# A change to a kernel

A Trainium2 kernel in raw Bass. Each change is traced through the code before it is run; then its result is given, and at the end why.

## The inputs

From the reference program:

~~~python
D_MODEL = 1024
BATCH = 1
SEQ = 512
DEPTH = 1
DEC_BATCH = 1
DEC_SEQ = 512
PAST_LEN = 128
RET_HEADS = 4
RET_DK = 128
RET_DV = 256
RET_CHUNK = 128
ATT_GROUPS = ((128, 1), (512, 4), (2048, 16))
ATT_HEADS_PER_GROUP = 8
ATT_HEADS = ATT_HEADS_PER_GROUP * len(ATT_GROUPS)
ATT_DH = 64
N_EXPERTS = 16
EC_CAPACITY_FACTOR = 2
EXPERT_HIDDEN = 2048
ROPE_THETA = 10000.0
EPS = 1e-6
N_BRANCHES = 2
RQ = RET_HEADS * RET_DK
RV = RET_HEADS * RET_DV
AQ = ATT_HEADS * ATT_DH
A_OUT = ATT_HEADS_PER_GROUP * ATT_DH
IN_COLS = 2 * RQ + 2 * RV + 3 * AQ + N_BRANCHES * D_MODEL
kernel_name = "hybrid_retention_dilated_attn_ec_moe_encoder"
_drawn_inputs = setup_inputs
def setup_inputs(seed: int = 0) -> dict:
    key = jax.random.key(seed)
    ks = jax.random.split(key, 20)
    f32 = jnp.float32
    def nrm(k, shape, scale):
        return jax.random.normal(k, shape, f32) * scale
    base_decay = jnp.log(1.0 - 2.0 ** (-5.0 - jnp.arange(RET_HEADS, dtype=f32)))
    return {
        "x_prompt": nrm(ks[0], (BATCH, SEQ, D_MODEL), 1.0),
        "x_sample": nrm(ks[1], (DEC_BATCH, DEC_SEQ, D_MODEL), 1.0),
        "norm_mix": 1.0 + nrm(ks[2], (DEPTH, D_MODEL), 0.02),
        "w_in": nrm(ks[3], (DEPTH, D_MODEL, IN_COLS), D_MODEL ** -0.5),
        "ret_log_decay_fwd": base_decay[None] * jnp.exp(nrm(ks[4], (DEPTH, RET_HEADS), 0.1)),
        "ret_log_decay_bwd": base_decay[None] * jnp.exp(nrm(ks[5], (DEPTH, RET_HEADS), 0.1)),
        "ret_norm": 1.0 + nrm(ks[6], (DEPTH, RV), 0.02),
        "w_ret_out": nrm(ks[7], (DEPTH, RV, D_MODEL), RV ** -0.5),
        "w_att_out": nrm(ks[8], (DEPTH, A_OUT, D_MODEL), A_OUT ** -0.5),
        "w_out": nrm(ks[9], (DEPTH, D_MODEL, D_MODEL), D_MODEL ** -0.5),
        "norm_ffn": 1.0 + nrm(ks[10], (DEPTH, D_MODEL), 0.02),
        "w_router": nrm(ks[11], (DEPTH, D_MODEL, N_EXPERTS), D_MODEL ** -0.5),
        "w_exp_gate": nrm(ks[12], (DEPTH, N_EXPERTS, D_MODEL, EXPERT_HIDDEN), D_MODEL ** -0.5),
        "w_exp_up": nrm(ks[13], (DEPTH, N_EXPERTS, D_MODEL, EXPERT_HIDDEN), D_MODEL ** -0.5),
        "w_exp_down": nrm(ks[14], (DEPTH, N_EXPERTS, EXPERT_HIDDEN, D_MODEL), EXPERT_HIDDEN ** -0.5),
        "norm_final": 1.0 + nrm(ks[15], (D_MODEL,), 0.02),
    }
def setup_inputs(seed=0):
    import zlib
    import numpy as np
    out = dict(_drawn_inputs(seed))
    spreads = {}
    factors = {'norm_mix': 3.18, 'ret_norm': 4.974, 'norm_ffn': 3.349, 'norm_final': 2.857}
    for name, (base, spread) in spreads.items():
        noise = np.random.default_rng([zlib.crc32(name.encode()), seed]).standard_normal(out[name].shape)
        drawn = base * np.exp(spread * noise) if base else spread * noise
        out[name] = __import__('jax').numpy.asarray(drawn.astype(out[name].dtype))
    for name, factor in factors.items():
        out[name] = (out[name] * factor).astype(out[name].dtype)
    return out
~~~

## The kernel

This version passes the check below. Parts that the changes do not touch are left out, as marked.

~~~python
from contextlib import ExitStack, contextmanager
import numpy as np
import concourse.bass as bass
from concourse import mybir
F32 = mybir.dt.float32
F32R = mybir.dt.float32r
BF16 = mybir.dt.bfloat16
F16 = mybir.dt.float16
U32 = mybir.dt.uint32
ALU = mybir.AluOpType
ACT = mybir.ActivationFunctionType
AXX = mybir.AxisListType.X
P = 128
D = 1024
KC = D // P
T = 512
NB = 2
NT = T // P
RH, RDK, RDV = 4, 128, 256
NG, HG, DH = 3, 8, 64
HP = HG // 2
NE, FH = 16, 2048
CAP = 2 * T // NE
RES = 4
WIN0 = 64
EPS = 1e-6
MASKED = -1.0e30
NA, NBC, NC = 256, 384, 256
UNIT = KC * NBC
HEADS_LOOP = RH - 1
PIECES = ((0, 3), (3, 6), (6, 8))
PER_HEAD = {"w": 6, "piece": 18, "proj": 24, "tr": 34, "sc": 20, "out": 6, "turn": 16, "rope": 16, "ret": 1,
            "score": 8, "step": 8, "link": 11}
PER_COL = {"w": 4, "piece": 4, "proj": 16, "mix": 4}
PER_BATCH = {"w": 44, "piece": 94, "proj": 176, "tr": 164, "sc": 80, "out": 28, "turn": 64, "rope": 64, "ret": 4,
             "score": 32, "step": 32, "mix": 16, "f": 8, "hi": 28, "lo": 20, "link": 54}
MK = 2
MN = 1024
RAW_SLOTS, SPLIT_SLOTS = 6, 4
UNITS = NE * 24
START = 1
class Tally:
    def __init__(self, slots=1):
        self.slots, self.items, self.laps, self.k = slots, 0, 0, 0
    def n(self, more=0):
        return self.items + (self.k + more)
    @property
    def slot(self):
        return self.k % self.slots
    @property
    def lap(self):
        return self.laps + self.k // self.slots
@contextmanager
def rolled(eng, count, tallies, per):
    with eng.Fori(0, count) as i:
        kept = {}
        for name, t in tallies.items():
            step = per.get(name, 0)
            assert step % t.slots == 0, name
            kept[name] = (t.items, t.laps, t.k)
            if step:
                t.items = t.items + i * step
                t.laps = t.laps + i * (step // t.slots)
        yield i
        for name, t in tallies.items():
            items, laps, k = kept[name]
            assert t.k - k == per.get(name, 0), (name, t.k - k, per.get(name, 0))
            t.items, t.laps, t.k = items, laps, k + count * per.get(name, 0)
def head_schedule(att, proj):
    tiles = [(u, i) for u in (range(3) if proj else (3,)) for i in range(NT)]
    out, behind = [], []
    def project(n):
        for _ in range(n):
            if tiles:
                u, i = tiles.pop(0)
                out.append(("P", u, i))
                if i < len(PIECES):
                    out.append(("W", i))
                if behind:
                    out.append(behind.pop(0))
                if u == 0:
                    behind.append(("R", 0, i))
    steps = 2 * NT
    for s in range(steps + 1):
        if att and s == 0:
            project(1)
        if att and s < steps:
            out.append(("S", s))
        if proj or s % 3:
            project(1)
        if att and s == NT + 1:
            out.append(("V", 0))
        if att and s > 0:
            out.append(("T", s - 1))
        project(1 if proj and s % 3 == 0 and s > 0 else 0)
    project(12)
    out.extend(behind)
    if att:
        out.append(("V", 1))
    return out
def retention_schedule():
# ... lines 102 to 104 left out
    for n in range(NG * NT):
        g, i = divmod(n, NT)
        out.append(("P", g, i))
        if i < len(PIECES):
            out.append(("W", i))
        if n in extra:
            out.append(extra[n])
        if behind:
            out.append(behind.pop(0))
        behind.append(("R", g, i))
    out.extend(behind)
    return out
def hybrid_encoder(nc, x, w_a, w_b, w_c, w_ca, w_d, w_router, gains, decays, norm_final,
# ... lines 118 to 120 left out
    with ctx:
        base = 16512
        cursor = [base]
        def put(name, shape, dt, at=None):
            size = int(np.prod(shape[1:])) * {F32: 4, F32R: 4, U32: 4, BF16: 2, F16: 2}[dt]
            size = -(-size // 32) * 32
            place = cursor[0] if at is None else at
            if at is None:
                cursor[0] += size
            return nc.alloc_sbuf_tensor_at(name, shape, dt, offset=place), place, size
        ident, _, _ = put("ident", [P, P], F32)
        rope_r, _, _ = put("rope_r", [P, NT, 2, RDK // 2], F32)
        rope_a, _, _ = put("rope_a", [P, RES, 2, DH // 2], F32)
        mask0, _, _ = put("mask0", [P, 7 * P], BF16)
        mask12, _, _ = put("mask12", [P, 2 * P], BF16)
        dist, _, _ = put("dist", [P, 2, 7 * P], F16)
        gain, _, _ = put("gain", [P, 3, KC], F32)
        decay_all, _, _ = put("decay_all", [P, RH, 2], F32)
        router, _, _ = put("router", [P, KC, NE], F32)
        small, small_at, _ = put("small", [P, 64], F32)
        aff_t, _, _ = put("aff_t", [NE, NB * T], F32)
        decay_cur = small[:, 0:2]
        ms = small[:, 4:8]
# ... lines 144 to 158 left out
        h_lo, _, _ = put("h_lo", [P, KC, T], F32R)
        ret_t, ret_at, _ = put("ret_t", [P, KC, T], F32)
        att_t, att_at, _ = put("att_t", [P, HP, T], F32)
        w_at = cursor[0]
        w_raw = [put(f"w_raw{i}", [P, UNIT], F32)[0] for i in range(2)]
        w_hi = [put(f"w_hi{i}", [P, UNIT], F32R)[0] for i in range(2)]
        w_lo = [put(f"w_lo{i}", [P, UNIT], F32R)[0] for i in range(2)]
        xt, _, _ = put("xt", [P, NT, D], F32, at=ret_at)
        merged, _, _ = put("merged", [P, NT, D], F32, at=ret_at)
        area = cursor[0]
        decay, _, _ = put("decay", [P, 7 * P], F32)
        qk_t = [put(f"qk_t{g}", [P, 2, T], F32)[0] for g in range(NG)]
        v_a = [put(f"v_a{g}", [P, RES, P], F32)[0] for g in range(NG)]
        prob = [put(f"prob{i}", [P, 6 * P], F32)[0] for i in range(2)]
        prob_t, _, _ = put("prob_t", [P, RES + 2, T], F32)
        rqk_t, _, _ = put("rqk_t", [P, 2, T], F32)
        v_r, _, _ = put("v_r", [P, NT, RDV], F32)
        swish, _, _ = put("swish", [P, NT, RDV], F32)
        sd, _, _ = put("sd", [P, NT, T], F32)
        rot1 = [put(f"rot1_{i}", [P, 256], F32)[0] for i in range(2)]
        rot2 = [put(f"rot2_{i}", [P, 256], F32)[0] for i in range(2)]
        assert cursor[0] <= 229344, cursor[0]
        top_end = cursor[0]
        cursor[0] = area
        r_hi, _, _ = put("r_hi", [P, KC, T], F32R)
        r_lo, _, _ = put("r_lo", [P, KC, T], F32R)
        cursor[0] = area
        norm2, _, _ = put("norm2", [P, NT, D], F32)
        norm2_t, _, _ = put("norm2_t", [P, 2, KC, P], F32)
        aff, _, _ = put("aff", [P, NT, NE], F32)
        tmp = [put(f"tmp{i}", [P, T], F32)[0] for i in range(2)]
        aff_pad, _, _ = put("aff_pad", [48, T], F32)
        best, _, _ = put("best", [48, CAP], F32)
        best_at, _, _ = put("best_at", [48, CAP], U32)
        best_f, _, _ = put("best_f", [48, CAP], F32)
        assert cursor[0] <= area + 65536
        cursor[0] = area + 32768
        a_hi, _, _ = put("a_hi", [P, HP, T], F32R)
        a_lo, _, _ = put("a_lo", [P, HP, T], F32R)
        gate_s = [put(f"gate_s{i}", [P, NT, NC], F32)[0] for i in range(2)]
        assert cursor[0] <= 229344
        cursor[0] = w_at
        m_raw = [put(f"m_raw{i}", [P, MK, MN], F32)[0] for i in range(RAW_SLOTS)]
        y_tile, _, _ = put("y_tile", [P, NB * NT, D], F32, at=w_at)
        out_tile = [put(f"out_tile{i}", [P, D], F32)[0] for i in range(2)]
        m_gate, _, _ = put("m_gate", [P, NE], F32)
        m_index, _, _ = put("m_index", [P, NE], U32)
        gate_now, _, _ = put("gate_now", [P, 8], F32)
        index_get, _, _ = put("index_get", [P, 8], U32)
        index_add, _, _ = put("index_add", [P, 8], U32)
        final_gain, _, _ = put("final_gain", [P, D], F32)
        assert cursor[0] <= area
        cursor[0] = h_at
        m_hi = [put(f"m_hi{i}", [P, MK, MN], F32R)[0] for i in range(SPLIT_SLOTS)]
        m_lo = [put(f"m_lo{i}", [P, MK, MN], F32R)[0] for i in range(2)]
        hid_hi, _, _ = put("hid_hi", [P, KC, P], F32R)
        assert cursor[0] <= att_at + 8192
        cursor[0] = area + 36864
        m_lo += [put(f"m_lo{i}", [P, MK, MN], F32R)[0] for i in range(2, SPLIT_SLOTS)]
        hid_lo, _, _ = put("hid_lo", [P, KC, P], F32R)
        assert cursor[0] <= 229344
        cursor[0] = area
        xs, _, _ = put("xs", [P, D], F32)
        xs_hi, _, _ = put("xs_hi", [P, KC, P], F32R)
        xs_lo, _, _ = put("xs_lo", [P, KC, P], F32R)
        m_swish, _, _ = put("m_swish", [P, MN], F32)
        hid, _, _ = put("hid", [P, MN], F32)
        scaled, _, _ = put("scaled", [P, D], F32)
        m_tmp = [put(f"m_tmp{i}", [P, T], F32)[0] for i in range(2)]
        assert cursor[0] <= area + 36864
        bank = [ctx.enter_context(nc.psum_tensor(f"bank{i}", [P, 2, 512], F32)) for i in range(4)]
        ps_proj, ps_tr, ps_sc, ps_out = bank
        ps_g, ps_t, ps_u, ps_d = bank
        def sem(name):
            return ctx.enter_context(nc.semaphore(name))
        s_const = sem("consts_loaded")
        s_x = [sem(f"x_loaded{i}") for i in range(NT)]
        s_xr = [sem(f"x_reloaded{i}") for i in range(NT)]
        s_wraw = [sem(f"weights_loaded{i}") for i in range(2)]
        s_whi = sem("weights_hi")
        s_wlo = [sem(f"weights_lo{i}") for i in range(2)]
        s_proj = sem("tile_projected")
        s_proj_free = [sem(f"projection_read{i}") for i in range(2)]
        s_tr = sem("transposed")
        s_tr_free = [sem(f"transposed_read{i}") for i in range(2)]
        s_sc = sem("scores_done")
        s_sc_free = [sem(f"scores_read{i}") for i in range(2)]
        s_out = sem("outputs_done")
        s_out_free = [sem(f"outputs_read{i}") for i in range(2)]
        s_gated = sem("outputs_gated")
        s_link = sem("vector_step_done")
        s_ms = sem("mean_square_ready")
        s_var = sem("inverse_variance_ready")
        s_rstd = sem("rstd_ready")
        s_xn = sem("tile_normalised")
        s_hi = sem("operand_hi")
        s_lo = sem("operand_lo")
        s_rope_x = sem("rotation_products")
        s_rope = sem("rotated")
        s_dexp = sem("decay_exponents")
# ... lines 259 to 267 left out
        s_gate = sem("first_gate_ready")
        s_n2 = sem("router_tile_normalised")
        s_shift = sem("router_shift")
        s_aff = sem("affinities")
        s_store_x = sem("mixed_tokens_stored")
        s_store_n = sem("normalised_tokens_stored")
        s_batch_stored = sem("batch_stored")
        s_best = sem("best_tokens")
        s_route = sem("routes_ready")
        s_mraw = [sem(f"expert_weights_loaded{i}") for i in range(RAW_SLOTS)]
        s_mhi = sem("expert_weights_hi")
        s_mlo = sem("expert_weights_lo")
        s_used = sem("expert_weights_used")
        s_mtr = sem("expert_transposed")
# ... lines 282 to 291 left out
        s_added_seen = sem("expert_output_add_seen")
        s_y = [sem(f"result_loaded{i}") for i in range(NB * NT)]
        s_ysq = sem("result_mean_square")
        s_yvar = sem("result_inverse_variance")
# ... lines 296 to 299 left out
        n_const = 10
        primed = [*s_wlo, s_batch_stored, s_n2, s_proj, *s_tr_free, s_lo, *s_proj_free, s_out,
                  *s_out_free, *s_sc_free, s_sm, s_merged, s_scaled, s_added_seen]
        def apart(eng, spacer):
            eng.sem_inc(spacer, 1)
        def mixer_tallies():
            return {"w": Tally(2), "proj": Tally(2), "tr": Tally(2), "sc": Tally(2), "out": Tally(2),
                    "turn": Tally(2), "rope": Tally(2), "ret": Tally(), "score": Tally(2),
                    "step": Tally(2), "mix": Tally(), "f": Tally(2), "hi": Tally(), "lo": Tally(),
                    "link": Tally(), "piece": Tally()}
        def some(*names):
            return {k: v for k, v in mixer_tallies().items() if k in names}
        def all_read(eng, frees, t):
            eng.wait_ge(frees[0], START + t.lap + t.slot)
            eng.wait_ge(frees[1], START + t.lap)
        def residual_added(eng, proj, i):
            eng.wait_ge(s_proj_free[i % 2], START + proj.lap - 1 + i // 2)
        def thirds(a, groups):
            return a.rearrange("p (g h d) -> p g h d", g=groups, h=2)
        block = ctx.enter_context(nc.Block())
        @block.sync
        def _(sp):
            for dst, src in ((ident[:, :], ident_c), (rope_r[:, :, :, :], rope_r_c),
                             (rope_a[:, :, :, :], rope_a_c), (mask0[:, :], mask0_c),
                             (mask12[:, :], mask12_c), (dist[:, :, :], dist_c), (gain[:, :, :], gains),
                             (decay_all[:, :, :], decays), (router[:, :, :], w_router)):
                sp.dma_start(dst, src).then_inc(s_const, 16)
            t = {"w": Tally(2)}
            w = t["w"]
            def load_unit(src, size):
                sp.wait_ge(s_wlo[w.slot], START + w.lap)
                sp.dma_start(w_raw[w.slot][:, 0:size], src).then_inc(s_wraw[w.slot], 16)
                w.k += 1
            def load_head(h):
                for u in range(3):
                    load_unit(w_a[h, u], KC * NA)
                for u in range(3):
                    load_unit(w_b[h, u], KC * NBC)
            with rolled(sp, NB, t, PER_BATCH) as b:
                sp.wait_ge(s_batch_stored, START + b)
                sp.wait_ge(s_n2, START + b * NT)
                apart(sp, s_apart_sp)
                for i in range(NT):
                    sp.dma_start(xt[:, i, :], x[b, i]).then_inc(s_x[i], 16)
                load_head(0)
                with rolled(sp, HEADS_LOOP, t, {"w": 6}) as h:
                    load_head(h + 1)
                with rolled(sp, D // NC, t, {"w": 4}) as n:
                    for u in range(3):
                        load_unit(w_c[n, u], KC * NC)
                    load_unit(w_ca[n], HP * NC)
                for n in range(D // NC):
                    load_unit(w_d[n], KC * NC)
                    if n == 1:
                        sp.wait_ge(s_tr, b * PER_BATCH["tr"] + 152)
                        apart(sp, s_apart_sp)
                        for i in range(NT):
                            sp.dma_start(xt[:, i, :], x[b, i]).then_inc(s_xr[i], 16)
            sp.wait_ge(s_proj, START + NB * PER_BATCH["proj"])
            sp.dma_start(final_gain[:, :], norm_final).then_inc(s_const, 16)
            mt = {"raw": Tally(RAW_SLOTS), "unit": Tally()}
            def load_expert_unit(src):
                raw, unit = mt["raw"], mt["unit"]
                if unit.k >= RAW_SLOTS:
                    sp.wait_ge(s_mlo, unit.n(1 - RAW_SLOTS))
                    apart(sp, s_apart_sp)
                sp.dma_start(m_raw[raw.slot][:, :, :], src.rearrange("(c p) n -> p c n", p=P))\
                    .then_inc(s_mraw[raw.slot], 16)
                raw.k += 1
                unit.k += 1
            def load_in(weights, e, f):
                for j in range(4):
                    load_expert_unit(weights[e, MK * P * j:MK * P * (j + 1), MN * f:MN * (f + 1)])
            def load_down(e, f):
                for j in range(4):
                    row = MN * f + MK * P * j
                    load_expert_unit(w_down[e, row:row + MK * P, :])
            def load_expert(e, last):
                load_in(w_gate, e, 1)
                load_in(w_up, e, 1)
                load_down(e, 0)
                if not last:
                    load_in(w_gate, e + 1, 0)
                    load_in(w_up, e + 1, 0)
                load_down(e, 1)
            load_in(w_gate, 0, 0)
            load_in(w_up, 0, 0)
            with rolled(sp, NE - 1, mt, {"raw": 24, "unit": 24}) as e:
                load_expert(e, False)
            load_expert(NE - 1, True)
            sp.wait_ge(s_added, 16 * NE)
            sp.wait_ge(s_mlo, UNITS)
            for i in range(NB * NT):
                sp.dma_start(y_tile[:, i, :], y[P * i:P * (i + 1), :]).then_inc(s_y[i], 16)
            for i in range(NB * NT):
                sp.wait_ge(s_yout, i + 1)
                sp.dma_start(out[i // NT, i % NT], out_tile[i % 2][:, :]).then_inc(s_stored[i % 2], 16)
            for i in range(2):
                sp.wait_ge(s_stored[i], 16 * NB * NT // 2)
        @block.gpsimd
        def _(pool):
            for each in primed:
                pool.sem_inc(each, START)
            t = some("turn", "mix", "proj")
            turn, mix, proj = t["turn"], t["mix"], t["proj"]
            def add_rotation():
                pool.wait_ge(s_rope_x, turn.n(1))
                pool.tensor_tensor(rot1[turn.slot][:, :], rot1[turn.slot][:, :], rot2[turn.slot][:, :],
                                   ALU.add).then_inc(s_rope, 1)
                turn.k += 1
            def add_rotations():
                for _ in range(NT + NG * NT):
                    add_rotation()
                proj.k += PER_HEAD["proj"]
            with rolled(pool, NB, t, PER_BATCH) as b:
                add_rotations()
                with rolled(pool, HEADS_LOOP, t, {"turn": 16, "proj": 24}):
                    add_rotations()
                pool.wait_ge(s_lo, START + b * PER_BATCH["lo"] + 20)
                apart(pool, s_apart_pool)
                with rolled(pool, D // NC, t, {"mix": 4, "proj": 16}) as n:
                    proj.k += 3 * NT
                    for i in range(NT):
                        pool.wait_ge(s_proj_free[proj.slot], START + proj.lap + 1)
                        pool.tensor_tensor(merged[:, i, bass.ds(n * NC, NC)], gate_s[0][:, i, :],
                                           gate_s[1][:, i, :], ALU.add).then_inc(s_merged, 1)
                        mix.k += 1
                        proj.k += 1
                proj.k += NT * (D // NC)
                for i in range(NT):
                    residual_added(pool, proj, i)
                    apart(pool, s_apart_pool)
                    pool.dma_start(y[bass.ds(b * T + i * P, P), :], xt[:, i, :]).then_inc(s_store_x, 16)
                for i in range(NT):
                    pool.wait_ge(s_n2, START + b * NT + i + 1)
                    apart(pool, s_apart_pool)
                    pool.dma_start(normed[bass.ds(b * T + i * P, P), :], norm2[:, i, :])\
                        .then_inc(s_store_n, 16)
                pool.wait_ge(s_store_x, b * (16 * NT) + 16 * NT)
                pool.wait_ge(s_store_n, b * (16 * NT) + 16 * NT)
                pool.sem_inc(s_batch_stored, 1)
            pool.wait_ge(s_store_x, 16 * NB * NT)
            pool.wait_ge(s_route, 1)
            def expert(e, last):
                if not last:
                    pool.wait_ge(s_mtr, e * 6 + 2)
                    pool.wait_ge(s_gather, e * 16 + 16)
                    pool.tensor_copy(index_get[:, 0:1], m_index[:, bass.ds(e + 1, 1)])\
                        .then_inc(s_igot, 1)
                    pool.wait_ge(s_igot, e * 2 + 2)
                    apart(pool, s_apart_pool)
                    pool.indirect_dma_start(
                        out=xs[:, :], out_offset=None, in_=normed,
                        in_offset=bass.IndirectOffsetOnAxis(ap=index_get[:, 0:1], axis=0)
                    ).then_inc(s_gather, 16)
                pool.tensor_copy(index_add[:, 0:1], m_index[:, bass.ds(e, 1)]).then_inc(s_igot, 1)
                pool.wait_ge(s_igot, e * 2 + (3 if not last else 2))
                pool.wait_ge(s_scaled, START + e + 1)
                apart(pool, s_apart_pool)
                pool.indirect_dma_start(
                    out=y, out_offset=bass.IndirectOffsetOnAxis(ap=index_add[:, 0:1], axis=0),
                    in_=scaled[:, :], in_offset=None, compute_op=ALU.add
                ).then_inc(s_added, 16)
                pool.wait_ge(s_added, e * 16 + 16)
                pool.sem_inc(s_added_seen, 1)
            pool.tensor_copy(index_get[:, 0:1], m_index[:, 0:1]).then_inc(s_igot, 1)
            pool.wait_ge(s_igot, 1)
            pool.indirect_dma_start(
                out=xs[:, :], out_offset=None, in_=normed,
                in_offset=bass.IndirectOffsetOnAxis(ap=index_get[:, 0:1], axis=0)
            ).then_inc(s_gather, 16)
            with pool.Fori(0, NE - 1) as e:
                expert(e, False)
            expert(NE - 1, True)
        @block.tensor
        def _(pe):
            t = some("w", "proj", "tr", "sc", "out", "rope", "ret", "step")
            w, proj, tr, sc, outs = t["w"], t["proj"], t["tr"], t["sc"], t["out"]
            def project(cols, chunks, hi, lo, tokens):
                sl = w.slot
                wh = w_hi[sl][:, 0:chunks * cols].rearrange("p (c n) -> p c n", c=chunks)
                wl = w_lo[sl][:, 0:chunks * cols].rearrange("p (c n) -> p c n", c=chunks)
                pe.wait_ge(s_proj_free[proj.slot], START + proj.lap)
                for c in range(chunks):
                    for n, (a, v) in enumerate(((hi, wh), (hi, wl), (lo, wh))):
                        last = pe.matmul(ps_proj[:, proj.slot, 0:cols], a[:, c, tokens], v[:, c, :],
                                         start=c == n == 0, stop=c == chunks - 1 and n == 2)
                last.then_inc(s_proj, 1)
                proj.k += 1
            def unit_ready():
                pe.wait_ge(s_wlo[w.slot], START + w.lap + 1)
            def transposes(ins, rows=P, cols=P):
                pe.wait_ge(s_tr_free[tr.slot], START + tr.lap)
                for j, a in enumerate(ins):
                    last = pe.transpose(ps_tr[0:cols, tr.slot, rows * j:rows * (j + 1)], a,
                                        ident[0:rows, 0:rows])
                last.then_inc(s_tr, 1)
                tr.k += 1
            def natural(i):
                return slice(i * P, (i + 1) * P)
            def residue(i):
                return slice(i, T, RES)
# ... lines 502 to 585 left out
            pe.wait_ge(s_const, 16 * (n_const - 1))
            with rolled(pe, NB, t, PER_BATCH) as b:
                for i in range(NT):
                    pe.wait_ge(s_xn, b * NT + i + 1)
# ... lines 590 to 598 left out
                def columns(last):
                    for u in (1, 2, 3) if last else (1, 2, 3, 0):
                        unit_ready()
                        if u == 2:
                            pe.wait_ge(s_lo, START + b * PER_BATCH["lo"] + 20)
                        for i in range(NT):
                            if u < 3:
                                a, l = ((h_hi, h_lo), (h_hi, h_lo), (r_hi, r_lo))[u]
                                project(NC, KC, a, l, natural(i))
                            else:
                                project(NC, HP, a_hi, a_lo, natural(i))
                        w.k += 1
# ... lines 611 to 623 left out
                for i in range(NT):
                    pe.wait_ge(s_n2, START + b * NT + i + 1)
                    for half in range(2):
                        transposes([norm2[:, i, natural(4 * half + j)] for j in range(4)])
# ... lines 628 to 642 left out
            pe.wait_ge(s_route, 1)
            mt = {"unit": Tally(), "slot": Tally(SPLIT_SLOTS), "tr": Tally(), "step": Tally(), "op": Tally()}
            unit, slot, mtr, step, op = mt["unit"], mt["slot"], mt["tr"], mt["step"], mt["op"]
            def use(ps, hi, lo, chunk, first, last):
                pe.wait_ge(s_mlo, unit.n(1))
                wh, wl = m_hi[slot.slot], m_lo[slot.slot]
                for k in range(MK):
                    for n, (a, v) in enumerate(((hi, wh), (hi, wl), (lo, wh))):
                        for half in range(2):
                            mm = pe.matmul(ps[:, half, :], a[:, chunk + k, :],
                                           v[:, k, 512 * half:512 * (half + 1)],
                                           start=first and k == n == 0,
                                           stop=last and k == MK - 1 and n == 2)
                mm.then_inc(s_used, 1)
                unit.k += 1
                slot.k += 1
            def gate_cols():
                pe.wait_ge(s_sg, step.n())
                for j in range(4):
                    use(ps_g, xs_hi, xs_lo, MK * j, j == 0, j == 3)
            def up_cols():
                pe.wait_ge(s_hid, step.n())
                for j in range(4):
                    use(ps_u, xs_hi, xs_lo, MK * j, j == 0, j == 3)
                step.k += 1
            def expert_transposes(ins):
                for half in range(2):
                    if mtr.k >= 2:
                        pe.wait_ge(s_tlo, mtr.n(-1))
                    for j in range(4):
                        last = pe.transpose(ps_t[:, half, natural(j)], ins[:, natural(4 * half + j)],
                                            ident[:, :])
                    last.then_inc(s_mtr, 1)
                    mtr.k += 1
            def hidden_transposes(nth):
                pe.wait_ge(s_hid, nth)
                expert_transposes(hid)
            def token_transposes(nth):
                pe.wait_ge(s_gather, nth)
                expert_transposes(xs)
            def operand_ready():
                pe.wait_ge(s_tlo, mtr.n())
            def down(e, f):
                operand_ready()
                if f == 0:
                    pe.wait_ge(s_scaled, START + e)
                for j in range(4):
                    use(ps_d, hid_hi, hid_lo, MK * j, f == 0 and j == 0, f == 1 and j == 3)
            def expert(e, last):
                gate_cols()
                hidden_transposes(e * 2 + 1)
                up_cols()
                if not last:
                    token_transposes(e * 16 + 32)
                down(e, 0)
                if not last:
                    gate_cols()
                hidden_transposes(e * 2 + 2)
                if not last:
                    up_cols()
                down(e, 1)
# ... lines 704 to 706 left out
            up_cols()
            with rolled(pe, NE - 1, mt, {"unit": 24, "slot": 24, "tr": 6, "step": 2}) as e:
                expert(e, False)
            expert(NE - 1, True)
        @block.scalar
        def _(act):
            t = some("w", "proj", "tr", "sc", "out", "turn", "ret", "score", "mix", "hi")
            w, proj, tr, outs = t["w"], t["proj"], t["tr"], t["out"]
            def split_unit(size, part=None):
                lo, hi = (0, 8) if part is None else PIECES[part]
                cols = slice(size // 8 * lo, size // 8 * hi)
                act.wait_ge(s_wraw[w.slot], w.lap * 16 + 16)
                act.wait_ge(s_proj, START + w.items * NT + (NT * (w.k - 1) if w.k >= 2 else 0))
                act.activation(w_hi[w.slot][:, cols], w_raw[w.slot][:, cols], ACT.Copy)\
                    .then_inc(s_whi, 1)
                if hi == 8:
                    w.k += 1
            def operand_hi(dst, src, scale=1.0):
                act.activation(dst, src, ACT.Copy, scale=scale).then_inc(s_hi, 1)
                t["hi"].k += 1
            def run(schedule, kind, sizes):
                ret, score = t["ret"], t["score"]
                sizes = list(sizes)
                for what, *arg in schedule:
# ... lines 731 to 805 left out
                    elif what == "A":
                        tr.k += 1
                        if arg[0] == 1:
                            ret.k += 1
                assert not sizes
            act.wait_ge(s_const, 16 * (n_const - 1))
            with rolled(act, NB, t, PER_BATCH) as b:
                act.wait_ge(s_batch_stored, START + b)
                for i in range(NT):
# ... lines 815 to 838 left out
                def outputs_hi(chunks):
                    for c in chunks:
                        if c < KC:
                            operand_hi(r_hi[:, c, :], ret_t[:, c, :], gain[:, 2, c:c + 1])
                        else:
                            operand_hi(a_hi[:, c - KC, :], att_t[:, c - KC, :])
                def gate(u, i):
                    act.wait_ge(s_proj, START + proj.n(1))
                    act.activation(gate_s[u][:, i, :], ps_proj[:, proj.slot, 0:NC], ACT.Sigmoid)\
                        .then_inc(s_proj_free[proj.slot], 1)
# ... lines 849 to 897 left out
                tr.k += 3 * NT
            mt = {"raw": Tally(RAW_SLOTS), "slot": Tally(SPLIT_SLOTS), "unit": Tally(), "done": Tally(),
                  "tr": Tally(), "step": Tally()}
            raw, slot, unit, done, mtr, step = mt.values()
            def split_units():
                for _ in range(4):
                    act.wait_ge(s_mraw[raw.slot], raw.lap * 16 + 16)
                    if unit.k >= SPLIT_SLOTS:
                        act.wait_ge(s_used, unit.n(1 - SPLIT_SLOTS))
                    act.activation(m_hi[slot.slot][:, :, :], m_raw[raw.slot][:, :, :], ACT.Copy)\
                        .then_inc(s_mhi, 1)
                    for x in (raw, slot, unit):
                        x.k += 1
            def swish_step():
                act.wait_ge(s_used, done.n())
                act.wait_ge(s_hid, step.n())
                act.activation(m_swish[:, :], ps_g[:, :, :], ACT.Silu).then_inc(s_sg, 1)
                step.k += 1
            def hidden_hi():
                for half in range(2):
                    act.wait_ge(s_mtr, mtr.n(1))
                    act.activation(hid_hi[:, 4 * half:4 * half + 4, :], ps_t[:, half, :], ACT.Copy)\
                        .then_inc(s_thi, 1)
                    mtr.k += 1
            def tokens_hi(nth):
                for half in range(2):
                    act.wait_ge(s_mf, nth + half)
                    act.activation(xs_hi[:, 4 * half:4 * half + 4, :], m_tmp[half][:, :], ACT.Copy)\
                        .then_inc(s_thi, 1)
                    mtr.k += 1
            def after(units=4):
                done.k += units
            def expert(e, last):
                after()
                split_units()
                swish_step()
                hidden_hi()
                after()
                split_units()
                if not last:
                    tokens_hi(e * 2 + 3)
                after()
                split_units()
                if not last:
                    after()
                    split_units()
                    swish_step()
                hidden_hi()
                if not last:
                    after()
                    split_units()
                after()
                if not last:
                    split_units()
                act.activation(gate_now[:, 0:1], m_gate[:, bass.ds(e, 1)], ACT.Copy).then_inc(s_gnow, 1)
                act.wait_ge(s_gnow, e + 1)
                act.wait_ge(s_used, done.n())
                act.wait_ge(s_added_seen, START + e)
                act.activation(scaled[:, :], ps_d[:, :, :], ACT.Copy, scale=gate_now[:, 0:1])\
                    .then_inc(s_scaled, 1)
            split_units()
            act.wait_ge(s_route, 1)
            tokens_hi(1)
            after()
            split_units()
            swish_step()
            after()
            split_units()
            per = {"raw": 24, "slot": 24, "unit": 24, "done": 24, "tr": 6, "step": 2}
            with rolled(act, NE - 1, mt, per) as e:
                expert(e, False)
            expert(NE - 1, True)
            for i in range(NB * NT):
                act.wait_ge(s_y[i], 16)
                act.wait_ge(s_ysq, i)
# ... lines 973 to 977 left out
        def _(dve):
# ... lines 979 to 981 left out
            def then(ins):
                ins.then_inc(s_link, 1)
                link.k += 1
                dve.wait_ge(s_link, link.n())
            def split_unit(size, part=None):
                lo, hi = (0, 8) if part is None else PIECES[part]
                cols = slice(size // 8 * lo, size // 8 * hi)
                dve.wait_ge(s_whi, t["piece"].n(1))
                ins = dve.tensor_tensor(w_lo[w.slot][:, cols], w_raw[w.slot][:, cols],
                                        w_hi[w.slot][:, cols].bitcast(F32), ALU.subtract)
                t["piece"].k += 1
                if hi == 8:
                    ins.then_inc(s_wlo[w.slot], 1)
                    w.k += 1
            def inverse(dst, src, width):
                then(dve.tensor_scalar(dst, src, 1.0 / width, EPS, ALU.mult, ALU.add))
                return dve.reciprocal(dst, dst)
# ... lines 999 to 1012 left out
            def scale_step():
                i = t["step"].slot
                dve.wait_ge(s_exp, t["step"].n(1))
                then(dve.reciprocal(pinv[:, i:i + 1], psum_row[:, i:i + 1]))
                dve.tensor_scalar(prob[i][:, :], prob[i][:, :], pinv[:, i:i + 1], None, ALU.mult)\
                    .then_inc(s_prob, 1)
                t["step"].k += 1
# ... lines 1020 to 1125 left out
            def operand_lo(dst, src, hi, scale=None):
                dve.wait_ge(s_hi, t["hi"].n(1))
                if scale is None:
                    ins = dve.tensor_tensor(dst, src, hi.bitcast(F32), ALU.subtract)
                else:
                    ins = dve.scalar_tensor_tensor(dst, src, scale, hi.bitcast(F32), ALU.mult, ALU.subtract)
                t["hi"].k += 1
                return ins
            dve.wait_ge(s_const, 16 * (n_const - 1))
            with rolled(dve, NB, t, PER_BATCH) as b:
                dve.wait_ge(s_ms, b * (2 * NT) + NT)
                inverse(ms_inv, ms, D).then_inc(s_var, 1)
# ... lines 1138 to 1143 left out
                def gained(i, half, which, dst, slot):
                    dve.tensor_tensor(dst, ps_tr[:, slot, :].rearrange("p (c n) -> p c n", c=4),
                                      gain[:, which, 4 * half:4 * half + 4].unsqueeze(2)
                                      .to_broadcast([P, 4, P]), ALU.mult).then_inc(s_tr_free[slot], 1)
                def hidden_operand_lo(i, half):
                    operand_lo(h_lo[:, 4 * half:4 * half + 4, P * i:P * (i + 1)],
                               tmp[t["lo"].k % 2][:, :].rearrange("p (c n) -> p c n", c=4),
                               h_hi[:, 4 * half:4 * half + 4, P * i:P * (i + 1)]).then_inc(s_lo, 1)
                    t["lo"].k += 1
# ... lines 1153 to 1170 left out
                def outputs_lo(chunks):
                    for c in chunks:
                        if c < KC:
                            ins = operand_lo(r_lo[:, c, :], ret_t[:, c, :], r_hi[:, c, :], gain[:, 2, c:c + 1])
                        else:
                            ins = operand_lo(a_lo[:, c - KC, :], att_t[:, c - KC, :], a_hi[:, c - KC, :])
                        ins.then_inc(s_lo, 1)
                        t["lo"].k += 1
# ... lines 1179 to 1219 left out
                        dve.tensor_tensor(dst, ps_proj[:, proj.slot, 0:NC], dst, ALU.add)\
                            .then_inc(s_proj_free[proj.slot], 1)
                        proj.k += 1
                        if i == 1 and n < D // NC - 1:
                            split_unit(KC * NC)
                dve.wait_ge(s_ms, b * (2 * NT) + 2 * NT)
                inverse(ms_inv, ms, D).then_inc(s_var, 1)
                dve.wait_ge(s_rstd, b * 2 + 2)
                for i in range(NT):
                    dve.tensor_scalar(norm2[:, i, :], xt[:, i, :], rstd[:, i:i + 1], None, ALU.mult)\
                        .then_inc(s_n2, 1)
                for i in range(NT):
                    for half in range(2):
                        dve.wait_ge(s_tr, tr.n(1))
                        gained(i, half, 1, norm2_t[:, i % 2, 4 * half:4 * half + 4, :], tr.slot)
                        tr.k += 1
                    dve.wait_ge(s_out, START + outs.n(1))
                    then(dve.reduce_max(soft[:, i:i + 1], ps_out[:, outs.slot, 0:NE], AXX))
                    dve.tensor_scalar(soft[:, i:i + 1], soft[:, i:i + 1], -1.0, None, ALU.mult)\
                        .then_inc(s_shift, 1)
                    dve.wait_ge(s_out_free[outs.slot], START + outs.lap + 1)
                    outs.k += 1
                    then(dve.reciprocal(soft_inv[:, i:i + 1], soft_sum[:, i:i + 1]))
                    dve.tensor_scalar(aff[:, i, :], aff[:, i, :], soft_inv[:, i:i + 1], None, ALU.mult)\
                        .then_inc(s_aff, 1)
                for i in range(NT):
                    dve.wait_ge(s_tr, tr.n(1))
                    dve.tensor_copy(aff_t[:, bass.ds(b * T + i * P, P)], ps_tr[0:NE, tr.slot, 0:P])\
                        .then_inc(s_tr_free[tr.slot], 1)
                    tr.k += 1
            all_read(dve, s_tr_free, tr)
            then(dve.memset(aff_pad[:, :], 0.0))
            dve.tensor_copy(aff_pad[0:NE, :], aff_t[:, 0:T])
            then(dve.tensor_copy(aff_pad[32:32 + NE, :], aff_t[:, T:2 * T]))
            for r in range(CAP // 8):
                eight = slice(8 * r, 8 * r + 8)
                then(dve.max(best[:, eight], aff_pad[:, :]))
                then(dve.max_index(best_at[:, eight], best[:, eight], aff_pad[:, :]))
                then(dve.match_replace(aff_pad[:, :], best[:, eight], aff_pad[:, :], -1.0))
            dve.tensor_copy(best_f[:, :], best_at[:, :]).then_inc(s_best, 1)
            dve.wait_ge(s_tr, tr.n(1))
            dve.tensor_copy(m_gate[0:CAP, :], ps_tr[0:CAP, tr.slot, 0:NE])
            then(dve.tensor_copy(m_gate[CAP:2 * CAP, :], ps_tr[0:CAP, tr.slot, 32:32 + NE]))
            tr.k += 1
            dve.wait_ge(s_tr, tr.n(1))
            dve.tensor_copy(m_index[0:CAP, :], ps_tr[0:CAP, tr.slot, 0:NE])
            dve.tensor_scalar(m_index[CAP:2 * CAP, :], ps_tr[0:CAP, tr.slot, 32:32 + NE], float(T), None,
                              ALU.add).then_inc(s_route, 1)
            mt = {"raw": Tally(RAW_SLOTS), "slot": Tally(SPLIT_SLOTS), "unit": Tally(), "done": Tally(),
                  "tr": Tally(), "step": Tally()}
            raw, slot, unit, done, mtr, step = mt.values()
            def split_units():
                for _ in range(4):
                    dve.wait_ge(s_mhi, unit.n(1))
                    dve.tensor_tensor(m_lo[slot.slot][:, :, :], m_raw[raw.slot][:, :, :],
                                      m_hi[slot.slot][:, :, :].bitcast(F32), ALU.subtract)\
                        .then_inc(s_mlo, 1)
                    for x in (raw, slot, unit):
                        x.k += 1
            def hidden_step():
                dve.wait_ge(s_used, done.n())
                dve.wait_ge(s_sg, step.n(1))
                dve.wait_ge(s_mtr, mtr.n())
                dve.tensor_tensor(hid[:, :].rearrange("p (a n) -> p a n", a=2), ps_u[:, :, :],
                                  m_swish[:, :].rearrange("p (a n) -> p a n", a=2), ALU.mult)\
                    .then_inc(s_hid, 1)
                step.k += 1
            def part(a, half):
                return a[:, 4 * half:4 * half + 4, :]
            def hidden_lo():
                for half in range(2):
                    dve.wait_ge(s_thi, mtr.n(1))
                    dve.tensor_tensor(part(hid_lo, half), ps_t[:, half, :].rearrange("p (c n) -> p c n", c=4),
                                      part(hid_hi, half).bitcast(F32), ALU.subtract).then_inc(s_tlo, 1)
                    mtr.k += 1
            def tokens_lo():
                for half in range(2):
                    dve.wait_ge(s_mtr, mtr.n(half + 1))
                    dve.tensor_tensor(m_tmp[half][:, :].rearrange("p (c n) -> p c n", c=4),
                                      ps_t[:, half, :].rearrange("p (c n) -> p c n", c=4),
                                      gain[:, 1, 4 * half:4 * half + 4].unsqueeze(2)
                                      .to_broadcast([P, 4, P]), ALU.mult).then_inc(s_mf, 1)
                for half in range(2):
                    dve.wait_ge(s_thi, mtr.n(1))
                    dve.tensor_tensor(part(xs_lo, half), m_tmp[half][:, :].rearrange("p (c n) -> p c n", c=4),
                                      part(xs_hi, half).bitcast(F32), ALU.subtract).then_inc(s_tlo, 1)
                    mtr.k += 1
            def after():
                done.k += 4
            def expert(last):
                after()
                split_units()
                hidden_lo()
                after()
                split_units()
                hidden_step()
                if not last:
                    tokens_lo()
                after()
                split_units()
                if not last:
                    after()
                    split_units()
                hidden_lo()
                if not last:
                    after()
                    split_units()
                    hidden_step()
                after()
                if not last:
                    split_units()
            dve.wait_ge(s_store_x, 16 * NB * NT)
            split_units()
            tokens_lo()
            after()
            split_units()
            after()
            split_units()
            hidden_step()
            per = {"raw": 24, "slot": 24, "unit": 24, "done": 24, "tr": 6, "step": 2}
            with rolled(dve, NE - 1, mt, per):
                expert(False)
            expert(True)
            dve.wait_ge(s_ysq, NB * NT)
            then(dve.tensor_scalar(y_inv, y_ms, 1.0 / D, EPS, ALU.mult, ALU.add))
            dve.reciprocal(y_inv, y_inv).then_inc(s_yvar, 1)
            dve.wait_ge(s_yrstd, 1)
            dve.wait_ge(s_const, 16 * n_const)
            for i in range(NB * NT):
                if i >= 2:
                    dve.wait_ge(s_stored[i % 2], 16 * (i // 2))
                dve.scalar_tensor_tensor(out_tile[i % 2][:, :], y_tile[:, i, :], y_ms[:, i:i + 1],
                                         final_gain[:, :], ALU.mult, ALU.mult).then_inc(s_yout, 1)
def rope_tables():
    f = np.float32
    ret_inv = f(1.0) / np.power(f(10000.0), np.linspace(0.0, 1.0, RDK // 2, dtype=f))
    att_inv = np.power(10000.0, -np.arange(0, DH, 2) / DH).astype(f)
    p, r = np.arange(P)[:, None], np.arange(RES)[None, :]
    ret = ((p + P * r).astype(f)[..., None] * ret_inv).astype(np.float64)
    att = ((RES * p + r).astype(f)[..., None] * att_inv).astype(np.float64)
    return [np.stack([np.cos(a), np.sin(a)], axis=2).astype(f) for a in (ret, att)]
def masks():
    q, k = np.arange(P)[:, None, None], np.arange(P)[None, None, :]
    shift = np.arange(-(RES - 1), RES)[None, :, None]
    near = np.abs(RES * (k - q) + shift) <= WIN0
    first = np.where(near, 0.0, MASKED).reshape(P, 7 * P)
    gap = np.arange(P)[None, :] - np.arange(P)[:, None]
    second = np.where(np.concatenate([np.abs(gap) <= WIN0, gap % RES == 0], axis=1), 0.0, MASKED)
    return first.astype(mybir.dt.np(BF16)), second.astype(mybir.dt.np(BF16))
def distances():
    d = np.arange(7 * P)[None, :] - (NT - 1) * P - np.arange(P)[:, None]
    return np.stack([np.maximum(d, 0), np.maximum(-d, 0)], axis=1).astype(np.float16)
def units(w):
    n, rows, cols = w.shape
    return np.ascontiguousarray(w.reshape(n, rows // P, P, cols).transpose(0, 2, 1, 3).reshape(n, P, -1))
def kernel(**inputs):
# ... lines 1376 to 1383 left out
    def cols(m, at, n):
        return m[:, at:at + n]
# ... lines 1386 to 1399 left out
    final = np.ascontiguousarray(np.broadcast_to(a["norm_final"][None, :], (P, D)))
    x = np.concatenate([a["x_prompt"], a["x_sample"]]).reshape(NB, NT, P, D)
    rope_r, rope_a = rope_tables()
    mask0, mask12 = masks()
# ... lines 1404 to 1413 left out
    args = [nc.dram_tensor(n, v.shape, mybir.dt.from_np(v.dtype), kind="ExternalInput").ap()
            for n, v in ins.items()]
    normed = nc.dram_tensor("normed", (NB * T, D), F32, kind="Internal").ap()
    y = nc.dram_tensor("y", (NB * T, D), F32, kind="Internal").ap()
    out = nc.dram_tensor("out", (NB, NT, P, D), F32, kind="ExternalOutput").ap()
    hybrid_encoder(nc, *args, normed, y, out)
    r = run_bass_kernel_spmd(nc, [ins], core_ids=[0])
    got = np.asarray(r.results[0]["out"]).reshape(NB, T, D)
    return got[0:1], got[1:2]
~~~

## The check

Each version is built for the chip and then run in the instruction-level simulator with its race detector on. The run must end, and the outputs must be finite and agree with the reference within bounds. A version can fail by a data race, a semaphore race, a deadlock, NaN or inf, wrong values, a read of memory that it has not written, or a refusal by the build. The simulator fills memory that was never written with NaN and refuses most reads of bytes that still belong to an earlier tile.

## Change 1, to the kernel above

~~~diff
--- before.py
+++ after.py
@@ -36,7 +36,7 @@
              "score": 32, "step": 32, "mix": 16, "f": 8, "hi": 28, "lo": 20, "link": 54}
 MK = 2
 MN = 1024
-RAW_SLOTS, SPLIT_SLOTS = 6, 4
+RAW_SLOTS, SPLIT_SLOTS = 8, 4
 UNITS = NE * 24
 START = 1
 class Tally:
@@ -198,7 +198,7 @@
         gate_s = [put(f"gate_s{i}", [P, NT, NC], F32)[0] for i in range(2)]
         assert cursor[0] <= 229344
         cursor[0] = w_at
-        m_raw = [put(f"m_raw{i}", [P, MK, MN], F32)[0] for i in range(RAW_SLOTS)]
+        m_raw = [put(f"m_raw{i}", [P, MK, MN], F32)[0] for i in range(RAW_SLOTS - 1)]
         y_tile, _, _ = put("y_tile", [P, NB * NT, D], F32, at=w_at)
         out_tile = [put(f"out_tile{i}", [P, D], F32)[0] for i in range(2)]
         m_gate, _, _ = put("m_gate", [P, NE], F32)
@@ -210,12 +210,17 @@
         assert cursor[0] <= area
         cursor[0] = h_at
         m_hi = [put(f"m_hi{i}", [P, MK, MN], F32R)[0] for i in range(SPLIT_SLOTS)]
-        m_lo = [put(f"m_lo{i}", [P, MK, MN], F32R)[0] for i in range(2)]
+        assert cursor[0] <= ret_at
+        cursor[0] = ret_at
         hid_hi, _, _ = put("hid_hi", [P, KC, P], F32R)
-        assert cursor[0] <= att_at + 8192
+        hid_lo, _, _ = put("hid_lo", [P, KC, P], F32R)
+        m_raw.append(put(f"m_raw{RAW_SLOTS - 1}", [P, MK, MN], F32)[0])
+        assert cursor[0] <= att_at
+        cursor[0] = att_at
+        m_lo = [put("m_lo0", [P, MK, MN], F32R)[0]]
+        assert cursor[0] <= w_at
         cursor[0] = area + 36864
-        m_lo += [put(f"m_lo{i}", [P, MK, MN], F32R)[0] for i in range(2, SPLIT_SLOTS)]
-        hid_lo, _, _ = put("hid_lo", [P, KC, P], F32R)
+        m_lo += [put(f"m_lo{i}", [P, MK, MN], F32R)[0] for i in range(1, SPLIT_SLOTS)]
         assert cursor[0] <= 229344
         cursor[0] = area
         xs, _, _ = put("xs", [P, D], F32)
@@ -360,6 +365,9 @@
             mt = {"raw": Tally(RAW_SLOTS), "unit": Tally()}
             def load_expert_unit(src):
                 raw, unit = mt["raw"], mt["unit"]
+                if unit.k == RAW_SLOTS - 1:
+                    sp.wait_ge(s_store_x, 16 * NB * NT)
+                    sp.wait_ge(s_n2, START + NB * NT)
                 if unit.k >= RAW_SLOTS:
                     sp.wait_ge(s_mlo, unit.n(1 - RAW_SLOTS))
                     apart(sp, s_apart_sp)
@@ -438,6 +446,10 @@
                 pool.wait_ge(s_store_x, b * (16 * NT) + 16 * NT)
                 pool.wait_ge(s_store_n, b * (16 * NT) + 16 * NT)
                 pool.sem_inc(s_batch_stored, 1)
+            for i in range(SPLIT_SLOTS):
+                pool.wait_ge(s_mhi, i + 1)
+                pool.tensor_tensor(m_lo[i][:, :, :], m_raw[i][:, :, :], m_hi[i][:, :, :].bitcast(F32),
+                                   ALU.subtract).then_inc(s_mlo, 1)
             pool.wait_ge(s_store_x, 16 * NB * NT)
             pool.wait_ge(s_route, 1)
             def expert(e, last):
@@ -1257,6 +1269,7 @@
                 then(dve.max_index(best_at[:, eight], best[:, eight], aff_pad[:, :]))
                 then(dve.match_replace(aff_pad[:, :], best[:, eight], aff_pad[:, :], -1.0))
             dve.tensor_copy(best_f[:, :], best_at[:, :]).then_inc(s_best, 1)
+            dve.wait_ge(s_store_x, 16 * NB * NT)
             dve.wait_ge(s_tr, tr.n(1))
             dve.tensor_copy(m_gate[0:CAP, :], ps_tr[0:CAP, tr.slot, 0:NE])
             then(dve.tensor_copy(m_gate[CAP:2 * CAP, :], ps_tr[0:CAP, tr.slot, 32:32 + NE]))
@@ -1328,8 +1341,8 @@
                 after()
                 if not last:
                     split_units()
-            dve.wait_ge(s_store_x, 16 * NB * NT)
-            split_units()
+            for x in (raw, slot, unit):
+                x.k += SPLIT_SLOTS
             tokens_lo()
             after()
             split_units()
~~~

### Trace

1. The diff, hunk by hunk.
 - `RAW_SLOTS` goes from 6 to 8. It sizes `m_raw`, `s_mraw`, and the raw tallies of sync, scalar and vector.
 - Seven `m_raw` tiles now sit at `w_at`. `out_tile`, `m_gate`, the index tiles and `final_gain` move up behind them.
 - `hid_hi`, `hid_lo` and `m_raw7` go to `ret_at`, `m_lo0` to `att_at`, and `m_lo1..3` to `area + 36864`.
 - Sync waits on `s_store_x` and `s_n2` before loading unit 7.
 - Pool computes `m_lo[0..3]` and increments `s_mlo` four times.
 - Vector's `s_store_x` wait moves ahead of the `m_gate` copies.
 - Vector's first `split_units()` is replaced by advancing three tallies by 4.

2. Space at `w_at`. The region is 2·12288·3 = 73728 bytes. Seven `m_raw` take 57344, `out_tile` takes 8192 to 65536, the five small tiles take 224, and `final_gain` takes 4096. The end is 69856, so `assert cursor[0] <= area` holds.

3. Space elsewhere. Four `m_hi` take 32768 bytes, the size of the two 16384-byte tiles `h_hi` and `h_lo`. The allocation of `h_hi` is left out, but its shape matches its uses. At `ret_at`, 4096 + 4096 + 8192 = 16384 reaches `att_at` exactly. `m_lo0` fills the 8192 bytes of `att_t`, ending at `w_at`. `m_lo1..3` end at `area + 61440`. The top layout sums to 3584 + 12288 + 6144 + 6144 + 12288 + 4096·3 + 8192 + 4096 = 65024 and already fits under 229344. All the asserts hold.

4. Tallies. `rolled` asserts `step % t.slots == 0`; 24 % 8 = 0. Sync's prologue loads units 0 to 7, and `unit.k` enters the loop at 8. So `unit.k == RAW_SLOTS - 1` fires once, for unit 7. Unit 8 reuses slot 0 and waits `s_mlo >= 1`; unit 31 reuses slot 7 and waits for 24; the last, unit 383, waits for 376. Each is the count after the slot's previous unit was subtracted. Scalar waits `raw.lap * 16 + 16`, which is 32 for unit 8. These agree.

5. Does loading `m_raw6` hit live data? It covers offsets 49152 to 57344, inside `w_lo[0]`. Sync first passes `sp.wait_ge(s_proj, START + NB * PER_BATCH["proj"])`. Per batch, 4·24 + 4·16 + 16 = 176, so every projection has ended. Vector's writes of `w_lo` reach the tensor engine through `s_wlo`, and hence sync through `s_proj`. No access is left unordered.

6. Does loading `m_raw7` hit `xt`? It covers `xt[:, 2:4, :]`. The readers after the residual adds are the stores to `y`, the mean-square pass, and `norm2`. The new waits ask 16·2·4 = 128 on `s_store_x` and 1 + 8 = 9 on `s_n2`. The latter is primed to 1 and gains 4 per batch. The mean square precedes `norm2` through `s_ms` and `s_rstd`. Both waits ask for the full total, and neither needs an expert step, so they neither race nor block for ever.

7. `m_gate` moves to offset 65536. `w_lo[1]` spans 61440 to 73728, and a `w_d` unit fills it to 69632, so the overlap is real. Vector writes `m_gate` after its residual adds, which read the last projections, and after the new `s_store_x` wait. Pool's index tiles follow the same store wait, `gate_now` is written after `s_route`, and `final_gain` is loaded after step 5's `s_proj` wait.

8. What does pool's `m_lo` write overlay? `m_lo0` lies on `att_t`. `m_lo1..3` lie on `a_hi`, `a_lo`, `gate_s` and older head tiles: the end of `prob_t`, `rqk_t`, `v_r`, `swish`, `sd`, and newly the first 512 bytes of `rot1[0]`. The router-stage tiles end at 31744 from `area`, below 36864. Pool has left its batch loop, so `pool.wait_ge(s_store_x, b * (16 * NT) + 16 * NT)` has passed for the last batch. Those stores needed residual adds, which needed the last projections. The tensor engine's earlier reads of `a_hi`, `sd` and `rot1` precede those. Pool's own `gate_s` reads led through `s_merged` to those projections. Scalar's old work precedes its `s_mhi` increments. Every old reader and writer is covered.

9. Is pool's operand set legal and written? `pool.tensor_tensor(m_lo[i][:, :, :], m_raw[i][:, :, :], m_hi[i][:, :, :].bitcast(F32), ...)` touches only SBUF, which suits GpSimd; the Trainium skill's PSUM page bars that engine from PSUM only. Scalar increments `s_mhi` to i + 1 after waiting for `s_mraw` and writing `m_hi[i]`. The dtypes are those vector used. The Trainium skill does not say how GpSimd treats an F32R output.

10. Can pool hang there? Scalar's first `split_units()` stands before `act.wait_ge(s_route, 1)`, and units 0 to 3 wait on no `s_used`. Sync loads them after the projections. So `s_mhi` reaches 4 without anything pool does later, and pool goes on to `s_route` and the gather. Vector's moved `s_store_x` wait depends on stores already issuable after the residual adds, so no cycle forms there.

11. Can vector's increments of `s_mlo` mix with pool's? Vector resumes at unit 4, slot 0, waiting `s_mhi >= 5`. Scalar reaches 5 after `s_used >= 1`, and the tensor engine's `use` of unit 0 itself waits only `s_mlo >= 1`. That alone would let vector increment while pool is at units 1 to 3.

12. A longer chain settles step 11. Use of unit 0 needs the `xs` operands. Vector builds `xs_lo`, and the factors for `xs_hi`, from token transposes, and those need the gather. Pool issues the gather after `pool.wait_ge(s_igot, 1)`, whose copy is queued behind the four subtractions. The Trainium skill's PSUM page calls GpSimd's queue strict FIFO. Its GPSIMD page adds that one core may run ahead, but an instruction completes only when all eight cores are done. Each core finishes its share of the subtractions before its share of the index copy, so the copy's completion follows all four increments. The tensor engine's prologue call of the token transposes is left out; `tokens_lo` still needs their `s_mtr` count. Thus counts 1 to 4 are pool's and 5 to 384 vector's.

13. Reuse around those slots. Scalar overwrites `m_hi[0]` for unit 4 after `s_used >= 1`, hence after `s_mlo >= 1`, when pool's read is done. Vector overwrites `m_lo[0]` after the same use. Sync overwrites `m_raw[0]` after `s_mlo >= 1`. For unit 5 the counts are 2 each. The total is 4 + 380 = `UNITS`, so the wait before loading `y_tile` is still met.

14. The removed vector call carried no `after()`, so `done` is unchanged, and `raw`, `slot` and `unit` all stand at 4. The later `hidden_step` still waits `s_used >= 8`. `hid_hi` and `hid_lo` now lie on `xt[:, 0:2, :]`. Their first writes follow `s_hid`, which follows vector's own `norm2` reads and its `s_store_x` wait. The loop variable `x` shadows the input in vector's function, and no printed line there reads that input.

15. Weighing: the riskiest new access is the pair of engines incrementing `s_mlo`. It is closed by pool's queue order before `pool.wait_ge(s_igot, 1)` and the gather that the first use needs. The tight layout at `ret_at` and `att_at` adds up exactly, and the `xt` reuse is guarded by the unit-7 waits. The remaining doubt is how F32R on pool is treated. The forecast is a pass.

Verdict before the run: it passes the check (chance of passing: 80 in 100).

### Result

The version passed the check.

## Why change 1 passed

A near version failed with a data race:

~~~text
RaceCondition: Single-core race (core 0)
WRITE(m_raw7_127) without proper synchronization with prior op READ(xt_70) which is DVE instruction #1471, but this WRITE is only synchronized with DVE instructions through #1466. The current op is SDMA packets on HWDGE queue of SP (qSPDynamicHW) engines 0,1,2,3,4,5,6,7,8,9,10,11,12,13,14,15 (#121 on engine 0).
[cut]
~~~

From that version to this one:

~~~diff
--- before.py
+++ after.py
@@ -368,4 +368,5 @@
                 if unit.k == RAW_SLOTS - 1:
                     sp.wait_ge(s_store_x, 16 * NB * NT)
+                    sp.wait_ge(s_n2, START + NB * NT)
                 if unit.k >= RAW_SLOTS:
                     sp.wait_ge(s_mlo, unit.n(1 - RAW_SLOTS))
~~~

The likeliest place to break was the new load into `m_raw7`. Starting at `ret_at`, `hid_hi` and `hid_lo` take 4096 bytes each, so `m_raw7` covers the second 8192 bytes of `xt`, which is `xt[:, 2:4, :]`. Sync loads it as unit 7, long before any expert step.

`sp.wait_ge(s_store_x, 16 * NB * NT)` asks for 128. That orders the residual adds and the stores to `y`, but vector still reads `xt` afterwards in `dve.tensor_scalar(norm2[:, i, :], xt[:, i, :], rstd[:, i:i + 1], None, ALU.mult)`. `sp.wait_ge(s_n2, START + NB * NT)` asks for 1 + 8 = 9, the value after the last of those reads.

The near version lacked only that `s_n2` line. Its message names a write of `m_raw7` by the SP queue against a read of `xt` by DVE instruction #1471, with the write ordered only through #1466. The five-instruction gap fits the two of `inverse` and then `norm2` for i = 0, 1, 2, so #1466 is likely the last residual add and #1471 the read of `xt[:, 2, :]`.

The rule comes from the message: a DMA write must be ordered after each prior read of the same bytes. Waiting for the stores does not order vector's later read.

The trace in hindsight. The forecast was right. Step 6 decided it: it placed `m_raw7` on `xt[:, 2:4, :]`, listed `norm2` among the readers and recounted the waits as 128 and 9. The sums 69856, 65024, 61440 and 31744 recount correctly, as do the 4 + 380 increments of `s_mlo`. The pass settles, for the simulator only, the doubt over an F32R output on pool in steps 9 and 15, and the `s_mlo` order argued in step 12. Step 3 rested on a left-out allocation of `h_hi`, and step 12 on a left-out prologue call, both said openly there. Nothing here was run on a chip.

To carry over. When a prefetch buffer is moved onto a tile that is both stored and read by an engine, list every reader of those exact bytes and check that the load's waits cover every one of them, since waiting for the stores does not cover a later compute read.
